# A change to a kernel

A Trainium2 kernel in raw Bass. Each change is traced through the code before it is run; then its result is given, and at the end why.

## The inputs

From the reference program:

~~~python
D_MODEL = 1024
BATCH = 1
SEQ = 2048
DEPTH = 2
DEC_BATCH = 8
DEC_SEQ = 8
PAST_LEN = 8192
PAGE_SIZE = 128
ATTN_HEADS = 8
KV_HEADS = 2
HEAD_DIM = 64
Q_PER_KV = ATTN_HEADS // KV_HEADS
ATTN_WIDTH = ATTN_HEADS * HEAD_DIM
KV_WIDTH = KV_HEADS * HEAD_DIM
WINDOW = 128
ROPE_THETA = 10000.0
HG_HEADS = 4
HG_DK = 128
HG_DV = 128
HG_KW = HG_HEADS * HG_DK
HG_VW = HG_HEADS * HG_DV
HG_CHUNK = 64
MIX_WIDTH = ATTN_WIDTH + HG_VW
IN_COLS = 2 * ATTN_WIDTH + 2 * KV_WIDTH + 2 * HG_KW + 2 * HG_VW
PLE_DIM = 256
DN_ALPHA = (2 * DEPTH) ** 0.25
DN_BETA = (8 * DEPTH) ** -0.25
NORM_EPS = 1e-5
NEG_INF = -1e30
kernel_name = 'hymba_swa_sink_hgrn2_deepnorm_decode_step'
_drawn_inputs = setup_inputs
def setup_inputs(seed: int = 0) -> dict:
    key = jax.random.key(seed)
    ks = jax.random.split(key, 20)
    cache_w = min(WINDOW, PAST_LEN)
    f32 = jnp.float32
    col_scale = jnp.concatenate([
        jnp.ones((ATTN_WIDTH + KV_WIDTH,), f32),
        jnp.full((KV_WIDTH,), DN_BETA, f32),
        jnp.ones((ATTN_WIDTH + 2 * HG_KW,), f32),
        jnp.full((HG_VW,), DN_BETA, f32),
        jnp.ones((HG_VW,), f32)])
    w_in = jax.random.normal(ks[7], (DEPTH, D_MODEL, IN_COLS), f32) * D_MODEL ** -0.5 * col_scale
    return {
        'x_prompt': jax.random.normal(ks[0], (BATCH, SEQ, D_MODEL), f32),
        'x_sample': jax.random.normal(ks[1], (DEC_BATCH, DEC_SEQ, D_MODEL), f32),
        'cache_k_win': jax.random.normal(ks[2], (DEPTH, DEC_BATCH, cache_w, KV_HEADS, HEAD_DIM), f32),
        'cache_v_win': jax.random.normal(ks[3], (DEPTH, DEC_BATCH, cache_w, KV_HEADS, HEAD_DIM), f32),
        'state_hgrn': 0.3 * jax.random.normal(ks[4], (DEPTH, DEC_BATCH, HG_HEADS, HG_DK, HG_DV), f32),
        'p_prompt': jax.random.normal(ks[5], (DEPTH, BATCH, SEQ, PLE_DIM), f32),
        'p_sample': jax.random.normal(ks[6], (DEPTH, DEC_BATCH, DEC_SEQ, PLE_DIM), f32),
        'w_in': w_in,
        'attn_sinks': 0.5 * jax.random.normal(ks[8], (DEPTH, ATTN_HEADS), f32),
        'attn_norm_g': 1.0 + 0.02 * jax.random.normal(ks[9], (DEPTH, ATTN_WIDTH), f32),
        'hg_lb_logits': 0.5 * jax.random.normal(ks[10], (DEPTH, HG_KW), f32),
        'hg_norm_g': 1.0 + 0.02 * jax.random.normal(ks[11], (DEPTH, HG_VW), f32),
        'w_out': jax.random.normal(ks[12], (DEPTH, MIX_WIDTH, D_MODEL), f32) * MIX_WIDTH ** -0.5 * DN_BETA,
        'ln_g': 1.0 + 0.02 * jax.random.normal(ks[13], (DEPTH, D_MODEL), f32),
        'ln_b': 0.02 * jax.random.normal(ks[14], (DEPTH, D_MODEL), f32),
        'w_ple_proj': jax.random.normal(ks[15], (DEPTH, PLE_DIM, D_MODEL), f32) * PLE_DIM ** -0.5,
        'w_ple_gate': jax.random.normal(ks[16], (DEPTH, D_MODEL, D_MODEL), f32) * D_MODEL ** -0.5,
    }
def setup_inputs(seed=0):
    import zlib
    import numpy as np
    out = dict(_drawn_inputs(seed))
    spreads = {}
    factors = {'attn_sinks': 8.0, 'attn_norm_g': 8.0, 'hg_norm_g': 8.0}
    for name, (base, spread) in spreads.items():
        noise = np.random.default_rng([zlib.crc32(name.encode()), seed]).standard_normal(out[name].shape)
        drawn = base * np.exp(spread * noise) if base else spread * noise
        out[name] = __import__('jax').numpy.asarray(drawn.astype(out[name].dtype))
    for name, factor in factors.items():
        out[name] = (out[name] * factor).astype(out[name].dtype)
    return out
~~~

## The kernel

This version passes the check below. Parts that the changes do not touch are left out, as marked.

~~~python
from contextlib import ExitStack
import numpy as np
import concourse.bass as bass
from concourse import mybir
F32 = mybir.dt.float32
F32R = mybir.dt.float32r
BF16 = mybir.dt.bfloat16
I32 = mybir.dt.int32
ALU = mybir.AluOpType
ACT = mybir.ActivationFunctionType
AX = mybir.AxisListType
P = 128
DEPTH = 2
D = 1024
KC = D // P
SEQ = 2048
DEC_BATCH, DEC_SEQ = 8, 8
DEC = DEC_BATCH * DEC_SEQ
NT = SEQ // P + 1
# ... lines 20 to 37 left out
LEVELS = (64, 32, 16, 8, 4, 2, 1)
NEAR = 32
NEAR_LEVELS = (16, 8, 4, 2, 1)
# ... lines 41 to 47 stand in the diff
    level_mm level_prod level_sub level_took ln_in logf_done lsig_done m_high m_in m_split max_done
    late_done mix_ps mix_st0 mix_st1 ms_done nmax_done normed o_done pT_act pT_dve pT_ps p_high p_in
    p_split ple_ps pnT_sb pv_done qT_sb qf_ps qkT_ps qkT_sb rden_done regrouped rope_mul rope_sum row_in
# ... lines 51 to 57 left out
    def __init__(self, sem, begun=0):
        self.sem, self.begun = sem, begun
    def at(self, value):
        return self.sem, value + self.begun
def following_phase(S, counts):
    return {n: Signal(signal.sem, signal.begun + counts.get(n, 0)) for n, signal in S.items()}
def wait(eng, signal, value):
    if not isinstance(value, int) or value > 0:
        eng.wait_ge(*signal.at(value))
def wait_apart(eng, passed, signal, value):
    eng.wait_ge(*signal.at(value))
    eng.sem_inc(passed.sem, 1)
# ... lines 70 to 81 left out
def counted(value, names):
    return {n: value for n in names.split()}
# ... lines 84 to 93 left out
RECURRENCE_COUNTS = {
    **counted(NT, "x_split x_high z_q z_f z_g z_v zqf_sb qf_ps act_abs act_exp act_ln qT_sb lsig_done kx_done bounds_done gap_done"),
# ... lines 96 to 102 stand in the diff
    **counted(NT, "m_high m_split mix_ps p_high p_split h_sum stats_done var_done ve_done rstd_done centred scaled h_done hT_ps"),
    **counted(NT, "h_high h_low gate_ps tanh_done ple_ps blend y_done"),
    **counted(16 * NT, "m_in row_in p_in"), "ln_in": 32, "y_st0": 16 * (PAIRS + 1), "y_st1": 16 * PAIRS,
    **counted(2 * KC + PC, "w_high w_split"), **counted(NT, "yT_ps yT_sb"), "yT_st": 16 * NT}
class Weights:
    def __init__(self, nc, name, chunks, cols, arrived, counts, rows, gain=lambda c: None, beside=(), apart=0):
        shape = [P, chunks, cols]
        self.chunks, self.arrived, self.counts, self.rows, self.gain = chunks, arrived, counts, rows, gain
        self.apart = apart
        if apart:
            self.sections = []
            with ExitStack() as space:
                for k, size in enumerate((apart, chunks - apart)):
                    shape = [P, size, cols]
                    with nc.sbuf_tensor(f"{name}_whole{k}", shape, F32) as whole:
# ... lines 118 to 121 left out
        with nc.sbuf_tensor(name + "_whole", shape, F32) as self.whole:
            pass
        with ExitStack() as space:
            self.low = space.enter_context(nc.sbuf_tensor(name + "_low", shape, F32R))
            self.high = space.enter_context(nc.sbuf_tensor(name + "_high", shape, F32R))
# ... lines 127 to 132 left out
    def parts(self, first, last):
        (_, low, high), start = (self.sections[0], 0) if last <= self.apart else (self.sections[1], self.apart)
        return high[:, first - start:last - start, :], low[:, first - start:last - start, :]
    def load(self, sp, dram, layer, first, last):
        for c in range(first, last):
            sp.dma_start(self.of(c)[0], self.rows(dram, layer, c)).then_inc(self.arrived[c], 16)
    def round(self, act, S, layer, c):
        act.wait_ge(self.arrived[c], self.counts(c, layer))
        whole, _, high = self.of(c)
        act.activation(high, whole, ACT.Copy,
                       scale=1.0 if self.gain(c) is None else self.gain(c)).then_inc(S["w_high"].sem, 1)
    def remainder(self, eng, S, c):
        whole, low, high = self.of(c)
        high = high.bitcast(F32)
# ... lines 147 to 165 left out
        self.raw = raw
        self.layer, self.dram, self.S, self.weights = layer, dram, S, weights
        self.xh, self.xl = ([weights.beside[f"{n}{k}"] for k in range(2)] for n in ("xh", "xl"))
        self.columns = {"q": slice(0, GW), "f": slice(GW, 2 * GW), "v": slice(2 * GW, 3 * GW), "g": slice(3 * GW, 4 * GW)}
        self.banks = {"q": self.Z[:, 0:512], "f": self.Z[:, 512:1024], "g": self.Z[:, 1024:1536], "v": self.Z[:, 1536:2048]}
        self.done = {"q": S["z_q"], "f": S["z_f"], "v": S["z_v"], "g": S["z_g"]}
    def load_x(self, sp, n):
        S = self.S
        sp.dma_start(self.raw[n][:, :, :], self.dram["xT0" if self.layer == 0 else "xT1"][token_tile(n)])\
            .then_inc((S["x_in0"], S["x_in1"])[n].sem, 16)
    def split_high(self, act, n):
        S = self.S
        act.wait_ge(*(S["x_in0"], S["x_in1"])[n].at(16))
        if n == 0:
            for q in range(4):
                part = act.activation(quarter(self.xh[0][:, :, :], q), strided(self.raw[0][:, :, :], q), ACT.Copy)
        else:
            part = act.activation(self.xh[n][:, :, :], self.raw[n][:, :, :], ACT.Copy)
        part.then_inc(S["x_high"].sem, 1)
    def split_low(self, eng, n):
        S = self.S
# ... lines 187 to 193 left out
        part.then_inc(S["x_split"].sem, 1)
    def project_high(self, pe, whats, c):
        S, w = self.S, self.weights
# ... lines 197 to 199 left out
        for what in whats:
# ... lines 201 to 203 left out
    def project_low(self, pe, whats, c):
        S, w = self.S, self.weights
        w.ready(pe, S, c)
        for what in whats:
            mm = pe.matmul(self.banks[what], self.xh[0][:, c, :], w.low[:, c, self.columns[what]], start=False, stop=(c == KC - 1))
            if c == KC - 1:
                mm.then_inc(self.done[what].sem, 1)
class OutputLead:
    def __init__(self, nc, layer, dram, S, weights, second):
        with nc.psum_tensor(f"o{layer}_MX", [P, D], F32) as self.MX, nc.psum_tensor(f"o{layer}_HT", [P, D], F32) as self.HT:
            pass
        with ExitStack() as space:
            def sb(name, shape, dt=F32):
                return space.enter_context(nc.sbuf_tensor(f"o{layer}_" + name, shape, dt))
            self.mraw = sb("mraw", [P, KC, P])
            mh, ml = (sb(f"{n}0", [P, KC, P], F32R) for n in ("mh", "ml"))
# ... lines 220 to 222 left out
            sb("between", [P, 24])
            self.xrow, self.ln_g, self.ln_b = sb("xrow", [P, D]), sb("ln_g", [P, D]), sb("ln_b", [P, D])
            self.mh, self.ml = ([a, sb(f"{n}1", [P, KC, P], F32R)] for n, a in (("mh", mh), ("ml", ml)))
# ... lines 226 to 229 left out
        self.layer, self.dram, self.S, self.weights = layer, dram, S, weights
        raw1, high1, low1 = second
        self.raw, self.high, self.low = (self.mraw, raw1), (mh, high1), (ml, low1)
    def load_m(self, sp, n):
        sp.dma_start(self.raw[n][:, :, :], self.dram["mixT"][n]).then_inc(self.S["m_in"].sem, 16)
# ... lines 235 to 238 left out
    def load_norm(self, sp):
        for to, name in ((self.ln_g, "ln_g"), (self.ln_b, "ln_b")):
# ... lines 241 to 250 stand in the diff
        act.activation(self.ph[:, :, :], self.praw[:, :, :], ACT.Copy).then_inc(self.S["p_high"].sem, 1)
# ... lines 252 to 255 left out
    def mix(self, pe, n, c):
        S, w = self.S, self.weights
        pe.wait_ge(*S["m_high"].at(n + 1))
        pe.wait_ge(*S["m_split"].at(n + 1))
        w.ready(pe, S, c)
        high, low = w.parts(0, KC)
# ... lines 262 to 265 left out
            mm.then_inc(S["mix_ps"].sem, 1)
class AttentionLead:
    def __init__(self, layer, dram, S, weights):
        self.layer, self.dram, self.S, self.weights = layer, dram, S, weights
        self.xh, self.xl = weights.beside["xh0"], weights.beside["xl0"]
    def load(self, sp, first, last):
        self.weights.load(sp, self.dram, self.layer, first, last)
    def round(self, act, first, last):
        for c in range(first, last):
            self.weights.round(act, self.S, self.layer, c)
    def remainder(self, dve, first, last):
        for c in range(first, last):
            self.weights.remainder(dve, self.S, c)
    def split_high(self, act, turned):
        act.activation(self.xh[:, :, :].rearrange("p c t -> p (c t)"), turned[:, :], ACT.Copy).then_inc(self.S["x_high"].sem, 1)
    def split_low(self, dve, turned):
        dve.wait_ge(*self.S["x_high"].at(1))
        dve.tensor_tensor(self.xl[:, :, :].rearrange("p c t -> p (c t)"), turned[:, :],
                          self.xh[:, :, :].bitcast(F32).rearrange("p c t -> p (c t)"), ALU.subtract)\
            .then_inc(self.S["x_split"].sem, 1)
def attention_phase(nc, block, layer, C, dram, S, weights, following, lead, given, prior):
    wh, wl = weights.high, weights.low
    with ExitStack() as ctx:
        def sb(name, shape, dt=F32):
            return ctx.enter_context(nc.sbuf_tensor(f"a{layer}_" + name, shape, dt))
        def ps(name, cols):
            return ctx.enter_context(nc.psum_tensor(f"a{layer}_" + name, [P, cols], F32))
        near = weights.beside
        xraw, xh, xl = ([near[f"{n}{k}"] for k in range(2)] for n in ("xraw", "xh", "xl"))
# ... lines 295 to 301 left out
        attnT, squared, per_row = sb("attnT", [P, 4, P]), sb("squared", [P, 4, P]), sb("per_row", [P, P])
# ... lines 303 to 316 left out
        Z = ps("Z", 1536)
# ... lines 318 to 326 left out
        own, before = slice(P, 2 * P), slice(0, P)
# ... lines 328 to 334 left out
            def store_mix(j, k):
                n = 2 * j + k
                sp.wait_ge(*S["uT_out"].at(n + 1))
                for s in range(KV):
                    for e in range(2):
                        of, to = slice(HD * s, HD * s + HD), slice(HD * e, HD * e + HD)
                        sp.dma_start(dram["mixT"][n - 1, to, 2 * s:2 * s + 2, :], mixT[k][of, e::2, :])\
                            .then_inc((S["mix_st0"], S["mix_st1"])[k].sem, 16)
# ... lines 343 to 404 left out
            def split_low(j, k):
                n = 2 * j + k
                pool.wait_ge(*S["x_high"].at(n + 1))
                wait(pool, S["z_g"], n - 1)
                pool.tensor_tensor(xl[k][:, :, :], xraw[k][:, :, :], xh[k][:, :, :].bitcast(F32),
                                   ALU.subtract).then_inc(S["x_split"].sem, 1)
# ... lines 411 to 449 left out
            def split_high(j, k):
                n = 2 * j + k
                act.wait_ge(*(S["x_in0"], S["x_in1"])[k].at(16 * j + 16))
                wait(act, S["z_g"], n - 1)
                act.activation(xh[k][:, :, :], xraw[k][:, :, :], ACT.Copy).then_inc(S["x_high"].sem, 1)
# ... lines 455 to 483 left out
                act.activation(kT[:, k, :], qkT[:, AW:QK], ACT.Copy).then_inc(S["qkT_sb"].sem, 1)
# ... lines 485 to 501 left out
                act.activation(squared[:, :, :], T[:, :], ACT.Square).then_inc(S["squared"].sem, 1)
# ... lines 503 to 540 left out
                           accum_out=ssq[:, :]).then_inc(S["squared"].sem, 1)
# ... lines 542 to 572 left out
        def _(dve):
# ... lines 574 to 592 left out
            def small_max(at, heads, sinks):
# ... lines 594 to 597 left out
                dve.tensor_tensor(sinkd[:, heads], nmax[:, heads], nsink[:, sinks], ALU.subtract)\
# ... lines 599 to 605 stand in the diff
                        else scores[:, heads, before]
# ... lines 607 to 680 left out
            dve.memset(v[1][:, :], 0.0).then_inc(S["zeroed"].sem, 1)
# ... lines 682 to 688 left out
                                     op0=ALU.is_ge, op1=ALU.add).then_inc(S["masks_done"].sem, 1)
            dve.wait_ge(*S["masks_done"].at(1))
            dve.tensor_scalar(sides[:, 1, :], sides[:, 0, :], -1.0, 1.0, ALU.mult, ALU.add).then_inc(S["masks_done"].sem, 1)
# ... lines 692 to 753 left out
        def _(pe):
# ... lines 755 to 795 left out
                t.then_inc(S["gT_ps"].sem, 1)
# ... lines 797 to 803 stand in the diff
                        for s in range(KV):
# ... lines 805 to 808 left out
                mm.then_inc(S["scores_done"].sem, 1)
# ... lines 810 to 863 left out
            mm.then_inc(S["scores_done"].sem, 1)
# ... lines 865 to 949 left out
def recurrence_phase(nc, block, layer, C, dram, S, weights, following, first_part, lead, given, prior):
    wh, wl = weights.high, weights.low
    with ExitStack() as ctx:
        def sb(name, shape, dt=F32):
            return ctx.enter_context(nc.sbuf_tensor(f"r{layer}_" + name, shape, dt))
        def ps(name, cols):
            return ctx.enter_context(nc.psum_tensor(f"r{layer}_" + name, [P, cols], F32))
# ... lines 957 to 959 left out
        xh, xl = first_part.xh, first_part.xl
# ... lines 961 to 977 left out
        Z, cols, banks = first_part.Z, first_part.columns, first_part.banks
# ... lines 979 to 982 left out
        NL = len(LEVELS)
# ... lines 984 to 990 left out
        def passed(n):
            return 0 if first(n) else NL * n + len(DEC_LEVELS) - NL
# ... lines 993 to 999 left out
        def _(sp):
# ... lines 1001 to 1003 left out
            def store_mix(n):
                sp.wait_ge(*S["uT_out"].at(n + 1))
                sp.dma_start(dram["mixT"][token_tile(n), :, GH:2 * GH, :], mixT[:, :, :]).then_inc(S["mix_st2"].sem, 16)
# ... lines 1007 to 1043 left out
            sp.wait_ge(*S["x_split"].at(NT))
            for k in range(2):
                sp.wait_ge(*sd_st[k].at(64))
# ... lines 1047 to 1065 stand in the diff
            sp.dma_start(dram["sp"][layer].rearrange("h k v -> k h v"), state[:, :, :]).then_inc(sd_st[0].sem, 16)
            store_mix(NT - 1)
        @block.gpsimd
        def _(pool):
            def split_low(n, k):
                pool.wait_ge(*S["x_high"].at(n + 1))
                wait(pool, S["z_v"], n - 1)
                pool.tensor_tensor(xl[k][:, :, :], xraw[:, :, :], xh[k][:, :, :].bitcast(F32),
                                   ALU.subtract).then_inc(S["x_split"].sem, 1)
            def level(n, l, h):
                i, at = l % 2, passed(n) + l
                pool.wait_ge(*S["level_exp"].at(at + 1))
                wait(pool, S["level_mm"], at - (1 if l else 0))
                for q_or_k, to, half in ((qT, qE[i][:, :, :].rearrange("p g (n t) -> p (g n) t", t=h), 1),
                                         (kT, halves(kE[i][:, :], h)[0], 0)):
                    op = pool.tensor_tensor(to, halves(flat(q_or_k), h)[half], halves(E[i][:, :], h)[half], ALU.mult)
                op.then_inc(S["level_prod"].sem, 1)
            def tile(n, levels):
# ... lines 1084 to 1090 left out
                if first(n):
                    pool.wait_ge(*S["ends_prod"].at(1))
                    pool.wait_ge(*S["zeroed"].at(2))
# ... lines 1094 to 1100 stand in the diff
            for zero in (near[:, :, :], A[:, :, :], kE[0][:, :], kE[1][:, :]):
# ... lines 1102 to 1104 left out
            pool.memset(resets[:, :, 0:1], 0.0).then_inc(S["zeroed"].sem, 1)
            pool.wait_ge(*prior["mix_st0"].at(64 * (PAIRS + 1)))
            pool.wait_ge(*prior["mix_st1"].at(64 * PAIRS))
            pool.wait_ge(*prior["win_st"].at(16 * (2 + 2 * DEC_BATCH + 2)))
            for zero in (u[:, :], kh[:, :, :]):
                pool.memset(zero, 0.0)
            pool.memset(ssq[:, :], 1.0).then_inc(S["zeroed"].sem, 1)
# ... lines 1112 to 1114 left out
            pool.memset(state[:, :, :], 0.0).then_inc(S["zeroed"].sem, 1)
# ... lines 1116 to 1122 left out
            with pool.Fori(2, PAIRS) as j:
# ... lines 1124 to 1126 left out
                tile(2 * j, LEVELS)
                split_low(2 * j + 2, 0)
# ... lines 1129 to 1138 stand in the diff
            def split_high(n, k):
                wait(act, S["x_in0"], 16 * n)
                wait(act, S["z_v"], n - 1)
                act.activation(xh[k][:, :, :], xraw[:, :, :], ACT.Copy).then_inc(S["x_high"].sem, 1)
            def copy_z(n):
                act.wait_ge(*S["z_f"].at(n + 1))
                wait(act, S["qf_ps"], n)
                act.activation(zqf[:, :, :], Z[:, 0:1024], ACT.Copy).then_inc(S["zqf_sb"].sem, 1)
# ... lines 1147 to 1171 left out
            def middle(n, levels, after=lambda l: None):
# ... lines 1173 to 1203 left out
                sq.then_inc(S["squared"].sem, 1)
# ... lines 1205 to 1234 left out
            def step(n, k, last=False):
# ... lines 1236 to 1251 stand in the diff
            step(1, 1)
            step(2, 0)
            with act.Fori(2, PAIRS) as j:
                step(2 * j - 1, 1)
# ... lines 1256 to 1271 stand in the diff
                dve.scalar_tensor_tensor(out=lsig[:, :, :].rearrange("p a c -> p (a c)"), in0=FG[:, :], scalar=0.0,
                                         in1=expo[:, :, :].rearrange("p a c -> p (a c)"), op0=ALU.min,
                                         op1=ALU.subtract).then_inc(S["lsig_done"].sem, 1)
                dve.wait_ge(*S["lsig_done"].at(n + 1))
                wait(dve, S["ends_prod"], n)
                wait(dve, S["diag_ps"], n)
# ... lines 1278 to 1287 left out
                                           C["log_lb"][:, g:g + 1], ALU.add, ALU.max)
# ... lines 1289 to 1294 stand in the diff
                wait(dve, S["ends_exp"], n)
                if first(n):
# ... lines 1297 to 1304 left out
            def sub_level(n, l, h):
                first, second = halves(flat(G), h)
# ... lines 1307 to 1311 left out
            def take_level(n, l, h, visited):
                src = level_bank(l)
                if h >= NEAR:
                    dve.wait_ge(*S["level_mm"].at(passed(n) + visited))
# ... lines 1316 to 1318 left out
                else:
                    mask = C["near"][:, NEAR_LEVELS.index(h), :].rearrange("p (n t) -> p n t", t=h)\
# ... lines 1321 to 1336 stand in the diff
                    sample_rows(sample)
                NLEV = len(levels)
                for l, h in enumerate(levels):
# ... lines 1340 to 1356 left out
                if first(n):
                    g8 = flat(G).rearrange("p (b t) -> p b t", t=DEC_SEQ)
                    dve.tensor_tensor(flat(kh).rearrange("p (b t) -> p b t", t=DEC_SEQ),
                                      g8[:, :, DEC_SEQ - 1:DEC_SEQ].to_broadcast([P, GW // DEC_SEQ, DEC_SEQ]), g8,
                                      ALU.subtract).then_inc(S["khx_done"].sem, 1)
                else:
                    wait(dve, S["khT_ps"], n)
# ... lines 1364 to 1369 stand in the diff
                dve.wait_ge(*S["update_ps"].at(n + 1))
# ... lines 1371 to 1385 left out
                    .then_inc(S["rows_done"].sem, 1)
# ... lines 1387 to 1393 left out
                op.then_inc(S["sd_done"].sem, 1)
# ... lines 1395 to 1404 left out
            scan.then_inc(S["dec_sum"].sem, 1)
# ... lines 1406 to 1411 left out
            def step(n, k, sample=None):
                middle(n, k, LEVELS, sample=sample)
                front(n + 1, 1 - k)
            step(1, 1)
            step(2, 0)
            for n in range(UPDATES, UPDATES + DEC_BATCH):
                step(n, n % 2, n - UPDATES)
            with dve.Fori(6, PAIRS) as j:
# ... lines 1420 to 1428 stand in the diff
        def _(pe):
            sem = {"q": S["z_q"], "f": S["z_f"], "v": S["z_v"], "g": S["z_g"]}
            used = {"q": S["qT_sb"], "f": S["kx_done"], "v": S["v_copied"], "g": S["gate_done"]}
            def project(n, k, what, first=0, last=KC):
                if first == 0:
                    pe.wait_ge(*S["x_split"].at(n + 1))
                    pe.wait_ge(*S["x_high"].at(n + 1))
                    if what == "q" and isinstance(n, int) and n == 1:
                        pe.wait_ge(*S["zqf_sb"].at(1))
                    else:
                        wait(pe, used[what], n)
# ... lines 1440 to 1445 stand in the diff
                pe.wait_ge(*S["zqf_sb"].at(n + 1))
                to = O if first(n) else banks["q"]
                for g in range(GH):
                    pe.transpose(fT[:, g, :], zqf[:, 1, g * P:(g + 1) * P], C["ident"][:, :])
                for g in range(GH):
                    t = pe.transpose(to[:, g * P:(g + 1) * P], zqf[:, 0, g * P:(g + 1) * P], C["ident"][:, :])
                t.then_inc(S["qf_ps"].sem, 1)
            def transpose_u(n):
                pe.wait_ge(*S["u_done"].at(n + 1))
                for g in range(GH):
                    t = pe.transpose(M[:, g * P:(g + 1) * P], u[:, g * P:(g + 1) * P], C["ident"][:, :])
                t.then_inc(S["uT_ps"].sem, 1)
            def level(n, l, h, sample=None):
# ... lines 1459 to 1475 left out
                mm.then_inc(S["level_mm"].sem, 1)
            def diagonal(n):
                wait(pe, S["uT_out"], n)
                for g in range(GH):
                    for r in range(0, P, NEAR):
                        mm = pe.matmul(M[r:r + NEAR, g * NEAR:(g + 1) * NEAR], kT[:, g, r:r + NEAR], qT[:, g, r:r + NEAR],
                                       start=True, stop=True)
                mm.then_inc(S["diag_ps"].sem, 1)
            def transpose_kh(n):
                pe.wait_ge(*S["ends_prod"].at(n + 1))
                pe.wait_ge(*S["near_done"].at(n + 1))
                for g in range(GH):
                    t = pe.transpose(M[:, g * P:(g + 1) * P], kh[:, g, :], C["ident"][:, :])
                t.then_inc(S["khT_ps"].sem, 1)
# ... lines 1490 to 1511 left out
                mm.then_inc(S["sd_mm"].sem, 1)
# ... lines 1513 to 1554 left out
                            mm.then_inc(S["sd_read"].sem, 1)
                        elif late_ones and g == GH - 2 and b == 3:
                            mm.then_inc(S["sd_read"].sem, 1)
# ... lines 1558 to 1582 left out
            for n in range(UPDATES, UPDATES + DEC_BATCH):
                step(n, n % 2, n - UPDATES)
            with pe.Fori(6, PAIRS) as j:
# ... lines 1586 to 1617 stand in the diff
    with ExitStack() as ctx:
        def ps(name):
            return ctx.enter_context(nc.psum_tensor(f"o{layer}_" + name, [P, D], F32))
        first = first_part
        mraw, mh, ml, praw, ph, pl, xrow, hb = first.mraw, first.mh, first.ml, first.praw, first.ph, first.pl, first.xrow, first.hb
# ... lines 1623 to 1626 left out
        MX, HT, GT, PL = first_part.MX, first_part.HT, ps("GT"), ps("PL")
        stored = (S["y_st0"], S["y_st1"])
        @block.sync
        def _(sp):
            def load_m(n):
                wait(sp, S["m_split"], n)
                sp.dma_start(mraw[:, :, :], dram["mixT"][tile_of(n)]).then_inc(S["m_in"].sem, 16)
# ... lines 1634 to 1649 left out
            def step(n, k):
                load_row(n + 2)
                load_p(n + 2)
                store_y(n, k)
                load_m(n + 3)
                if not (isinstance(n, int) and n == 0):
                    store_yT(n - 1)
# ... lines 1657 to 1680 left out
        def _(pool):
            def split_m(n, k):
                pool.wait_ge(*S["m_high"].at(n + 1))
                wait(pool, S["mix_ps"], n - 1)
                pool.tensor_tensor(ml[k][:, :, :], mraw[:, :, :], mh[k][:, :, :].bitcast(F32), ALU.subtract)\
                    .then_inc(S["m_split"].sem, 1)
            def split_p(n):
                pool.wait_ge(*S["p_high"].at(n + 1))
                wait(pool, S["ple_ps"], n)
                pool.tensor_tensor(pl[:, :, :], praw[:, :, :], ph[:, :, :].bitcast(F32), ALU.subtract)\
# ... lines 1691 to 1697 stand in the diff
            def affine(n, k):
# ... lines 1699 to 1701 left out
                pool.tensor_tensor(hb[k][:, :], hb[k][:, :], ln_b[:, :], ALU.add).then_inc(S["h_done"].sem, 1)
# ... lines 1703 to 1709 stand in the diff
                if not (isinstance(n, int) and n == 0):
                    split_m(n + 2, k)
                root(n + 1)
                affine(n + 1, 1 - k)
                split_p(n + 1)
# ... lines 1715 to 1724 left out
        def _(act):
            def split_m(n, k):
                act.wait_ge(*S["m_in"].at(16 * n + 16))
                wait(act, S["mix_ps"], n - 1)
                act.activation(mh[k][:, :, :], mraw[:, :, :], ACT.Copy).then_inc(S["m_high"].sem, 1)
# ... lines 1730 to 1733 left out
            def high_h(n):
                act.wait_ge(*S["hT_ps"].at(n + 1))
                wait(act, S["gate_ps"], n)
                act.activation(hh[:, :, :], HT[:, :], ACT.Copy).then_inc(S["h_high"].sem, 1)
# ... lines 1738 to 1741 left out
            def copy_yT(n):
                if not more:
                    return
# ... lines 1745 to 1751 stand in the diff
            for c in range(KC + 6, weights.chunks):
                weights.round(act, S, layer, c)
            def step(n, split=None):
                high_h(n)
                if split is not None:
                    split_m(*split)
                if not (isinstance(n, int) and n == 0):
                    copy_yT(n - 1)
                gate_tanh(n)
                split_p(n + 1)
# ... lines 1762 to 1789 left out
        def _(dve):
            def add_row(n, k, mixed=MX):
                dve.wait_ge(*S["mix_ps"].at(n + 1))
# ... lines 1793 to 1798 left out
            def norm(n, k):
                dve.wait_ge(*S["h_sum"].at(n + 1))
# ... lines 1801 to 1807 stand in the diff
                dve.tensor_scalar(hb[k][:, :], hb[k][:, :], mv[:, 0:1], rstd[:, 0:1], ALU.subtract, ALU.mult)\
# ... lines 1809 to 1831 left out
            def step(n, k):
                low_h(n)
                add_row(n + 1, 1 - k)
                norm(n + 1, 1 - k)
                embed(n, k)
# ... lines 1837 to 1846 left out
            if more:
                lead.remainder(dve, 4, 5)
                lead.split_low(dve, HT)
                lead.remainder(dve, 5, KC)
# ... lines 1851 to 1859 stand in the diff
                                       stop=(c == chunks - 1 and a is low))
                return mm
            halves = (slice(0, 512), slice(512, 1024))
            def mix(n, half, k):
                if half == 0:
                    pe.wait_ge(*S["m_high"].at(n + 1))
                    pe.wait_ge(*S["m_split"].at(n + 1))
                    wait(pe, S["h_sum"], 1 if isinstance(n, int) and n == 2 else n)
                mm = product((MX, halves[half]), mh[k], ml[k], mixing, KC)
                if half == 1:
                    mm.then_inc(S["mix_ps"].sem, 1)
# ... lines 1871 to 1903 left out
            def step(n, k, mixes=True):
# ... lines 1905 to 1910 left out
                    turn_y(n - 1, 1 - k)
# ... lines 1912 to 1919 stand in the diff
                pe.wait_ge(*S["w_split"].at(KC + c + 1))
                for half in halves:
# ... lines 1922 to 1924 left out
            pe.wait_ge(*S["w_split"].at(weights.chunks))
# ... lines 1926 to 1936 left out
class Constants:
    def __init__(self, C, dram, S, sb):
        self.C, self.dram, self.S = C, dram, S
        self.logits, self.top, self.e = sb("logits", [P, DEPTH, GH]), sb("c_top", [P, GH]), sb("c_e", [P, DEPTH, GH])
        self.total, self.inverse, self.lb = sb("total", [P, GH]), sb("inverse", [P, GH]), sb("lb", [P, GH])
        self.rest, self.first = sb("rest", [P, GH]), sb("first", [P, GH])
        self.bounds, self.none = sb("bounds", [P, DEPTH, 2, GH]), sb("none", [P, DEPTH, GH])
        self.done = 0
    def load(self, act):
        C, dram, S = self.C, self.dram, self.S
        act.dma_start(C["ident"][:, :], dram["ident"][:, :]).then_inc(S["const_in"].sem, 16)
        act.dma_start(C["sinks"][:, :, :], dram["sinks"][:, :, :]).then_inc(S["const_in"].sem, 16)
        act.dma_start(self.logits[:, :, :], dram["logits"][:, :, :]).then_inc(S["const_in"].sem, 16)
    def load_masks(self, sp):
        C, dram, S = self.C, self.dram, self.S
# ... lines 1952 to 1958 left out
            sp.dma_start(C["diagonal"][rows, :], dram["diagonal"][rows, rows]).then_inc(S["gains_in"].sem, 16)
# ... lines 1960 to 1978 left out
        e, total, first, lb, rest = self.e, self.total, self.first, self.lb, self.rest
# ... lines 1980 to 2002 left out
def program(nc, dram):
    with ExitStack() as ctx:
        def sb(name, shape, dt=F32):
            return ctx.enter_context(nc.sbuf_tensor(name, shape, dt))
        S = semaphores(nc, ctx, SEMAPHORES)
# ... lines 2008 to 2037 left out
        S = following_phase(S, {"gains_in": 12 * 16})
# ... lines 2039 to 2067 left out
    levels = np.zeros((P, len(LEVELS), P // 2), np.int32)
# ... lines 2069 to 2077 left out
        lead, cols = prompt.shape[:-2], prompt.shape[-1]
# ... lines 2079 to 2123 left out
~~~

## The check

Each version is built for the chip and then run in the instruction-level simulator with its race detector on. The run must end, and the outputs must be finite and agree with the reference within bounds. A version can fail by a data race, a semaphore race, a deadlock, NaN or inf, wrong values, a read of memory that it has not written, or a refusal by the build. The simulator fills memory that was never written with NaN and refuses most reads of bytes that still belong to an earlier tile.

## Change 1, to the kernel above

~~~diff
--- before.py
+++ after.py
@@ -41,7 +41,7 @@
 DEC_LEVELS = (4, 2, 1)
 UPDATES = 3
 SEMAPHORES = """
-    dec_sum pool_passed dve_passed pe_passed masks_done
+    dec_sum passed low_read masks_done
     A_done act_abs act_exp act_ln blend bounds_done kc_in centred const_dve const_exp const_in
     den_done diag_ps ends_exp ends_prod exp_done gains_in gap_done gap_exp gap_ln gate_done gate_ps
     hT_ps h_done h_high h_low h_sum k_exp kcT_ps kcT_sb khT_ps khT_sb khx_done kx_done level_exp
@@ -96,7 +96,7 @@
     **counted(NT, "gap_exp gap_ln logf_done sum_done sig_done gate_done k_exp v_copied khx_done ends_exp ends_prod near_done"),
     **counted(NT, "A_done khT_ps khT_sb diag_ps o_done update_ps squared ms_done rstd_done normed u_done uT_ps uT_out state_done"),
     **counted(len(LEVELS) * (NT - 1) + len(DEC_LEVELS), "level_sub level_exp level_prod level_mm level_took"),
-    **counted(DEC_BATCH, "rows_done sd_mm sd_done sd_read"), **counted(1, "dec_sum late_done"), "zeroed": 3,
+    **counted(DEC_BATCH, "rows_done sd_mm sd_done sd_read"), **counted(1, "dec_sum late_done low_read"), "zeroed": 3,
     **counted(96, "sd_in0 sd_in1"), **counted(32, "sd_in2 sd_in3"), "sd_st0": 80, "sd_st1": 64, "gains_in": 16, "mix_st2": 16 * NT,
     "x_in0": 16 * (NT - 1), "x_in1": 16, "w_high": KC, "w_split": KC}
 OUTPUT_COUNTS = {
@@ -241,10 +241,12 @@
             sp.dma_start(to[:, :], self.dram[name][self.layer].partition_broadcast(P)).then_inc(self.S["ln_in"].sem, 16)
     def split_high(self, act, n):
         act.wait_ge(*self.S["m_in"].at(16 * n + 16))
-        act.activation(self.high[n][:, :, :], self.raw[n][:, :, :], ACT.Copy).then_inc(self.S["m_high"].sem, 1)
+        wait(act, self.S["mix_ps"], n - 1)
+        act.activation(self.high[n % 2][:, :, :], self.raw[n % 2][:, :, :], ACT.Copy).then_inc(self.S["m_high"].sem, 1)
     def split_low(self, pool, n):
         pool.wait_ge(*self.S["m_high"].at(n + 1))
-        pool.tensor_tensor(self.low[n][:, :, :], self.raw[n][:, :, :], self.high[n][:, :, :].bitcast(F32), ALU.subtract)\
+        wait(pool, self.S["mix_ps"], n - 1)
+        pool.tensor_tensor(self.low[n % 2][:, :, :], self.raw[n % 2][:, :, :], self.high[n % 2][:, :, :].bitcast(F32), ALU.subtract)\
             .then_inc(self.S["m_split"].sem, 1)
     def split_p_high(self, act):
         act.wait_ge(*self.S["p_in"].at(16))
@@ -599,7 +601,7 @@
                     .then_inc(S["sinkd_done"].sem, 1)
             def row_max(j, k):
                 n = 2 * j + k
-                wait_apart(dve, S["dve_passed"], S["scores_done"], n + 1)
+                wait_apart(dve, S["passed"], S["scores_done"], n + 1)
                 for s in range(KV):
                     heads = slice(4 * s, 4 * s + 4)
                     beyond = never[:, :].unsqueeze(1).to_broadcast([P, 4, P]) if isinstance(n, int) and n == 1 \
@@ -797,7 +799,7 @@
             def score(j, k):
                 n = 2 * j + k
                 wait(pe, S["exp_done"], KV * n)
-                wait_apart(pe, S["pe_passed"], S["qkT_sb"], n + 1)
+                wait_apart(pe, S["passed"], S["qkT_sb"], n + 1)
                 first_key = P if k == 0 else 0
                 for i in range(4):
                     for r in (0, 64):
@@ -1047,19 +1049,22 @@
             sp.wait_ge(*S["gains_in"].at(16))
             sp.wait_ge(*S["mix_st2"].at(16 * (NT - 3)))
             lead.load_m(sp, 0)
+            sp.wait_ge(*S["z_v"].at(NT - 1))
+            sp.wait_ge(*lead.S["m_in"].at(16))
+            lead.load_m(sp, 1)
+            sp.wait_ge(*S["low_read"].at(1))
+            following.load(sp, dram, layer, 0, KC)
             store_mix(NT - 3)
-            sp.wait_ge(*S["z_v"].at(NT - 1))
-            lead.load_m(sp, 1)
             sp.wait_ge(*S["z_v"].at(NT))
-            following.load(sp, dram, layer, 0, following.chunks // 2)
+            following.load(sp, dram, layer, KC, KC + 2)
             sp.wait_ge(*S["qf_ps"].at(NT))
             sp.wait_ge(*S["sum_done"].at(NT))
             lead.load_row(sp)
             lead.load_p(sp)
             sp.wait_ge(*lead.S["m_split"].at(1))
             sp.dma_start(lead.mraw[:, :, :], lead.dram["mixT"][2]).then_inc(lead.S["m_in"].sem, 16)
+            following.load(sp, dram, layer, KC + 2, following.chunks)
             store_mix(NT - 2)
-            following.load(sp, dram, layer, following.chunks // 2, following.chunks)
             sp.wait_ge(*S["gate_done"].at(NT))
             lead.load_norm(sp)
             sp.wait_ge(*S["state_done"].at(NT))
@@ -1094,7 +1099,7 @@
                     pool.tensor_copy(late[:, :, DEC_SEQ:], later_half(qG)).then_inc(S["late_done"].sem, 1)
             def root(n):
                 wait(pool, S["u_done"], n)
-                wait_apart(pool, S["pool_passed"], S["squared"], n + 1)
+                wait_apart(pool, S["passed"], S["squared"], n + 1)
                 pool.tensor_scalar(ms[:, :], ssq[:, :], 1.0 / DK, EPS, ALU.mult, ALU.add).then_inc(S["ms_done"].sem, 1)
                 pool.wait_ge(*S["ms_done"].at(n + 1))
                 pool.tensor_tensor(rstd[:, :], ms[:, :], C["neg_half"][:, 0:GH], ALU.pow).then_inc(S["rstd_done"].sem, 1)
@@ -1129,10 +1134,11 @@
                 root(2 * j)
             tile(NT - 2, LEVELS)
             lead.split_low(pool, 0)
+            lead.split_low(pool, 1)
             root(NT - 2)
-            lead.split_low(pool, 1)
             tile(NT - 1, LEVELS)
             lead.split_p_low(pool)
+            lead.split_low(pool, 2)
             root(NT - 1)
         @block.scalar
         def _(act):
@@ -1236,16 +1242,20 @@
                 def after(l):
                     if l == 1 and last:
                         lead.split_high(act, 0)
-                    elif l == 6 and last:
-                        lead.split_high(act, 1)
                     elif l == 1:
                         split_high(n + 2, k)
                     if l == 5:
                         copy_z(n + 1)
+                        if last:
+                            following.round(act, lead.S, layer, 0)
+                            following.round(act, lead.S, layer, 1)
                 middle(n, LEVELS, after)
                 front_log(n + 1)
                 gather(n)
                 copy_khT(n)
+                if last:
+                    following.round(act, lead.S, layer, 2)
+                    lead.split_high(act, 1)
                 front_exp(n + 1)
                 squares(n)
                 copy_v(n + 1)
@@ -1256,16 +1266,20 @@
                 step(2 * j, 0)
             n = NT - 1
             step(n - 1, 1, True)
-            following.round(act, lead.S, layer, 0)
-            middle(n, LEVELS, lambda l: following.round(act, lead.S, layer, l + 1))
+            following.round(act, lead.S, layer, 3)
+            def rounds(l):
+                if l < 4:
+                    following.round(act, lead.S, layer, l + 4)
+            middle(n, LEVELS, rounds)
+            lead.split_p_high(act)
+            lead.split_high(act, 2)
             gather(n)
-            lead.split_p_high(act)
             copy_khT(n)
             squares(n)
             copy_uT(n)
         @block.vector
         def _(dve):
-            def front(n, k):
+            def front(n, k, between=lambda: None):
                 dve.wait_ge(*S["act_ln"].at(n + 1))
                 wait(dve, S["kx_done"], n)
                 wait(dve, S["gate_done"], n)
@@ -1289,6 +1303,7 @@
                 op.then_inc(S["bounds_done"].sem, 1)
                 dve.wait_ge(*S["bounds_done"].at(n + 1))
                 dve.tensor_tensor(expo[:, 0, :], expo[:, 0, :], expo[:, 1, :], ALU.subtract).then_inc(S["gap_done"].sem, 1)
+                between()
                 dve.wait_ge(*S["gap_ln"].at(n + 1))
                 dve.tensor_tensor(lsig[:, 0, :], expo[:, 1, :], expo[:, 0, :], ALU.add).then_inc(S["logf_done"].sem, 1)
                 dve.wait_ge(*S["logf_done"].at(n + 1))
@@ -1321,16 +1336,16 @@
                         .unsqueeze(1).to_broadcast([P, GH, NEAR // (2 * h), h])
                     if l:
                         dve.wait_ge(*S["level_took"].at(passed(n) + l))
-                    wait_apart(dve, S["dve_passed"], S["level_mm"], passed(n) + visited)
+                    wait_apart(dve, S["passed"], S["level_mm"], passed(n) + visited)
                     op = dve.copy_predicated(near[:, :, :].rearrange("p g (n s t) -> p g n s t", s=2, t=h)[:, :, :, 1, :], mask,
                                              src[:, 0:GH * NEAR // 2].rearrange("p (g n t) -> p g n t", g=GH, t=h))
                 op.then_inc(S["level_took"].sem, 1)
             def take_near(n, levels):
                 dve.wait_ge(*S["level_took"].at(passed(n) + len(levels)))
-                wait_apart(dve, S["dve_passed"], S["diag_ps"], n + 1)
+                wait_apart(dve, S["passed"], S["diag_ps"], n + 1)
                 dve.copy_predicated(near[:, :, :], C["diagonal"][:, :].unsqueeze(1).to_broadcast([P, GH, NEAR]),
                                     M[:, 0:GH * NEAR].rearrange("p (g t) -> p g t", g=GH)).then_inc(S["near_done"].sem, 1)
-            def middle(n, k, levels, after=lambda l: None, sample=None):
+            def middle(n, k, levels, after=lambda l: None, sample=None, taken_two=lambda: None):
                 second = isinstance(n, int) and n == 1
                 dve.wait_ge(*S["sum_done"].at(n + 1))
                 if sample is not None:
@@ -1364,6 +1379,8 @@
                     dve.tensor_tensor(kh[:, :, :], G[:, :, P - 1:P].to_broadcast([P, GH, P]), G[:, :, :],
                                       ALU.subtract).then_inc(S["khx_done"].sem, 1)
                 for l in range(NLEV - 3 if NLEV > 3 else 0, NLEV):
+                    if l == NLEV - 1:
+                        taken_two()
                     take_level(n, l, levels[l], min(l // 2 * 2 + 2, NLEV))
                 take_near(n, levels)
             def new_state(n):
@@ -1420,9 +1437,15 @@
                 step(2 * j - 1, 1)
                 step(2 * j, 0)
             n = NT - 1
-            step(n - 1, 1)
-            middle(n, 0, LEVELS, lambda l: following.remainder(dve, lead.S, l))
-            following.remainder(dve, lead.S, NL)
+            def first_two():
+                following.remainder(dve, lead.S, 0)
+                following.remainder(dve, lead.S, 1)
+            middle(n - 1, 1, LEVELS, taken_two=first_two)
+            front(n, 0, lambda: following.remainder(dve, lead.S, 2))
+            def remainders(l):
+                if l < 5:
+                    following.remainder(dve, lead.S, l + 3)
+            middle(n, 0, LEVELS, remainders)
             new_state(n)
             gated(n, 0)
         @block.tensor
@@ -1440,6 +1463,21 @@
                 c = cols[what]
                 mm = split_products(pe, banks[what], xh[k], xl[k], wh[:, :, c], wl[:, :, c],
                                     range(first, last), first == 0, last == KC)
+                if last == KC:
+                    mm.then_inc(sem[what].sem, 1)
+            def project_low(n, k, what):
+                if what == "q":
+                    pe.wait_ge(*S["x_split"].at(n + 1))
+                    pe.wait_ge(*S["x_high"].at(n + 1))
+                pe.wait_ge(*used[what].at(n))
+                for c in range(KC):
+                    mm = pe.matmul(banks[what], xh[k][:, c, :], wl[:, c, cols[what]], start=(c == 0), stop=False)
+                return mm
+            def project_high(n, k, what, first=0, last=KC):
+                for c in range(first, last):
+                    for x in (xh[k], xl[k]):
+                        mm = pe.matmul(banks[what], x[:, c, :], wh[:, c, cols[what]], start=False,
+                                       stop=(c == KC - 1 and x is xl[k]))
                 if last == KC:
                     mm.then_inc(sem[what].sem, 1)
             def transpose_qf(n):
@@ -1586,32 +1624,58 @@
                 step(2 * j - 1, 1)
                 step(2 * j, 0)
             n = NT - 1
-            step(n - 1, 1)
+            later = (n, 0)
+            for what in "qfvg":
+                mm = project_low(*later, what)
+            mm.then_inc(S["low_read"].sem, 1)
+            project_high(*later, "q", 0, 2)
+            level(n - 1, 0, LEVELS[0])
+            level(n - 1, 1, LEVELS[1])
+            project_high(*later, "q", 2, KC)
+            project_high(*later, "f", 0, 3)
+            transpose_u(n - 2)
+            level(n - 1, 2, LEVELS[2])
+            level(n - 1, 3, LEVELS[3])
+            project_high(*later, "f", 3, KC)
+            project_high(*later, "g", 0, 2)
+            level(n - 1, 4, LEVELS[4])
+            level(n - 1, 5, LEVELS[5])
+            project_high(*later, "g", 2, 4)
+            transpose_qf(n)
+            project_high(*later, "g", 4, KC)
+            level(n - 1, 6, LEVELS[6])
+            diagonal(n - 1)
+            project_high(*later, "v")
+            transpose_kh(n - 1)
+            output_and_update(n - 1)
             pe.wait_ge(*S["qT_sb"].at(NT))
             pe.wait_ge(*S["kx_done"].at(NT))
-            lead.mix(pe, 0, 0)
+            for c in range(4):
+                lead.mix(pe, 0, c)
             level(n, 0, LEVELS[0])
             level(n, 1, LEVELS[1])
             transpose_u(n - 1)
+            lead.mix(pe, 0, 4)
+            lead.mix(pe, 0, 5)
+            level(n, 2, LEVELS[2])
+            level(n, 3, LEVELS[3])
+            lead.mix(pe, 0, 6)
+            lead.mix(pe, 0, 7)
             pe.wait_ge(*S["gate_done"].at(NT))
             pe.wait_ge(*S["v_copied"].at(NT))
+            level(n, 4, LEVELS[4])
+            level(n, 5, LEVELS[5])
             lead.mix(pe, 1, 0)
-            lead.mix(pe, 0, 1)
             lead.mix(pe, 1, 1)
-            for l in (2, 4):
-                level(n, l, LEVELS[l])
-                level(n, l + 1, LEVELS[l + 1])
-                for c in (l, l + 1):
-                    lead.mix(pe, 0, c)
-                    lead.mix(pe, 1, c)
             level(n, 6, LEVELS[6])
             diagonal(n)
-            lead.mix(pe, 0, NL - 1)
+            lead.mix(pe, 1, 2)
+            lead.mix(pe, 1, 3)
             transpose_kh(n)
-            lead.mix(pe, 1, NL - 1)
+            lead.mix(pe, 1, 4)
             output_and_update(n)
-            lead.mix(pe, 0, NL)
-            lead.mix(pe, 1, NL)
+            for c in range(5, KC):
+                lead.mix(pe, 1, c)
             transpose_u(n)
 def output_phase(nc, block, layer, C, dram, S, weights, lead, first_part, prior):
     more = layer < DEPTH - 1
@@ -1691,7 +1755,7 @@
                     .then_inc(S["p_split"].sem, 1)
             def root(n):
                 wait(pool, S["centred"], n)
-                wait_apart(pool, S["pool_passed"], S["var_done"], n + 1)
+                wait_apart(pool, S["passed"], S["var_done"], n + 1)
                 pool.tensor_scalar(ve[:, :], mv[:, 1:2], 1.0, EPS, ALU.mult, ALU.add).then_inc(S["ve_done"].sem, 1)
                 pool.wait_ge(*S["ve_done"].at(n + 1))
                 pool.tensor_tensor(rstd[:, :], ve[:, :], C["neg_half"][:, 0:1], ALU.pow).then_inc(S["rstd_done"].sem, 1)
@@ -1703,7 +1767,6 @@
             root(0)
             pool.wait_ge(*S["ln_in"].at(32))
             pool.wait_ge(*prior["mix_st2"].at(16 * NT))
-            split_m(2, 0)
             pool.wait_ge(*prior["sd_st0"].at(80))
             affine(0, 0)
             def step(n, k):
@@ -1745,7 +1808,6 @@
                 act.wait_ge(*S["yT_ps"].at(n + 1))
                 wait(act, S["yT_st"], 16 * n)
                 act.activation(yT[:, :, :], HT[:, :], ACT.Copy).then_inc(S["yT_sb"].sem, 1)
-            split_m(2, 0)
             for c in range(KC, KC + 6):
                 weights.round(act, S, layer, c)
             high_h(0)
@@ -1801,7 +1863,7 @@
                 for i in range(2):
                     op = dve.bn_stats(stats[:, i, :], hb[k][:, i * 512:(i + 1) * 512])
                 op.then_inc(S["stats_done"].sem, 1)
-                wait_apart(dve, S["dve_passed"], S["stats_done"], n + 1)
+                wait_apart(dve, S["passed"], S["stats_done"], n + 1)
                 dve.bn_aggr(mv[:, :], stats[:, :, :]).then_inc(S["var_done"].sem, 1)
                 dve.wait_ge(*S["var_done"].at(n + 1))
                 dve.wait_ge(*S["rstd_done"].at(n + 1))
@@ -1851,9 +1913,9 @@
         @block.tensor
         def _(pe):
             mixing, gating, embedding = (weights.parts(*chunks) for chunks in ((0, KC), (KC, 2 * KC), (2 * KC, 2 * KC + PC)))
-            def product(out, high, low, parts, chunks):
+            def product(out, high, low, parts, chunks, first=0, last=None):
                 wh, wl = parts
-                for c in range(chunks):
+                for c in range(first, chunks if last is None else last):
                     for a, b in ((high, wh), (high, wl), (low, wh)):
                         w = b[:, c, out[1]]
                         mm = pe.matmul(out[0][:, out[1]], a[:, c, :], w, start=(c == 0 and a is high and b is wh),
@@ -1912,8 +1974,9 @@
                 gate(n)
                 ple(n)
             mix(2, 0, 0)
+            product((MX, halves[1]), mh[0], ml[0], mixing, KC, 0, 4)
             turn_h(0, 0)
-            mix(2, 1, 0)
+            product((MX, halves[1]), mh[0], ml[0], mixing, KC, 4, KC).then_inc(S["mix_ps"].sem, 1)
             pe.wait_ge(*S["h_high"].at(1))
             pe.wait_ge(*S["h_low"].at(1))
             for c in range(KC):
~~~

### Trace

1. Hunks in diff order.
   - `SEMAPHORES`: three `*_passed` names become `passed`; `low_read` is new, with count 1.
   - `OutputLead.split_high/split_low`: index `n % 2`, plus a wait on `mix_ps` at n-1.
   - `wait_apart` calls on dve, pe and pool use `S["passed"]`.
   - Sync queue: `load_m(1)` and weight chunks 0..7 move earlier, then KC..KC+2, then the rest.
   - Pool: `split_low` 1 moves before `root(NT - 2)`; `split_low` 2 is added.
   - Act: rounds 0,1 at l==5, round 2 and `split_high` 1 after `copy_khT`, rounds 3..7, `split_high` 2.
   - DVE: `between` and `taken_two` callbacks, remainders 0..7.
   - PE: `project_low`, `project_high`, unrolled tile 15, regrouped `lead.mix`.
   - Output phase: `split_m(2, 0)` removed on pool and act; the second half of `mix(2)` is cut around `turn_h`.

2. `passed`. `wait_apart` does `eng.wait_ge(...)`, then `eng.sem_inc(passed.sem, 1)`. Three engines now increment one semaphore. Could a wait be met by mixed increments? No printed line waits on `passed`; it appears only as the second argument of `wait_apart`. A per-phase base for it matters to nobody. `low_read` has one increment on PE and one wait, `S["low_read"].at(1)`, and its count of 1 carries the base to layer 1.

3. What `low_read` protects. Recurrence weights hold 8 chunks of 4·512 columns: low is 64 KiB and high is 64 KiB per partition, with `whole` placed where low lies. The output weights have section 0 of 8·1024·4 = 32 KiB low plus 32 KiB high. If both start at one address, section 0 lies exactly over the old `wl`. The placement lines are partly left out. Section 1 starts at 64 KiB, over `wh`.
   - Chunks 0..7 load after `low_read`. Chunks 8 and up load after `z_v` at NT=17.
   - `low_read` is on the last matmul of `for what in "qfvg"`, and matmuls complete in order, so every read of `wl` is over. `project_high` reads only `wh`.
   - `z_v` 17 comes from the last projection: the order is q, f, g, v. So `wh` is free when it fires.

4. PSUM accumulation. `project_low` has `start=(c == 0)` and `stop=False`; `project_high` has `start=False` throughout and stop on the last xl product. The three products per chunk are all present: xh·wl, xh·wh, xl·wh. The four groups sit in four different banks, so no first-matmul clear touches another group. Transposes of tile 16 into the q bank come after z_q and after `zqf_sb` 17, so q was copied. The g group is open then, but in bank 1024:1536. Levels and `diagonal` use other tensors (M and the level banks).

5. Can `project_low` deadlock? It waits `used[what].at(16)`: qT_sb, kx_done, v_copied and gate_done, all 16, before `level(15, 0)`.
   - v_copied 16 comes from `copy_v(15)` in act's step 14, after `squares(14)`, which needs PE's output of 14, issued earlier.
   - gate_done 16 belongs to tile 15. Its producer is left out. In the passing code PE waited for the gate of tile 16 after levels 0 and 1 only, so the gate needs at most those.
   - Without those matmuls the pool can still do products l=0 and l=1 (waits `at - 1` = passed(15)+0 for l=1); l=2 needs one level_mm. The remaining three takes of seven come after the level loop, so the first take inside it is probably around l=3. A gate placed early in `middle`, as its place beside `sig_done` suggests, is free of PE. This remains the open point.

6. Act and Sync in step 15. Sync: load_m(0), z_v 16, m_in 16, load_m(1), low_read, loads, then `store_mix(14)`. Does act need that store before round 0 at l==5? `mixT` must be free of store 13, which is waited for with `mix_st2` 16·14. `copy_uT(14)` needs `transpose_u(14)`, which PE issues after level 1 of tile 15. Round 0 needs `arrived[0]`, released by low_read. No cycle arises.

7. DVE. `taken_two` asks for w_high 2, from act at l==5 after `copy_z(16)`, which needs z_f 17; PE finishes f after level 3. `between` needs w_high 3, from round 2 after `copy_khT(15)`. That needs near_done 16 (already given by `take_near(15)`) and pool's ends_prod 16. Act's `front_log(16)` precedes it, and `gap_done` precedes `between()`. It closes.

8. Tile 16 on PE. `lead.mix(0, 0..3)` stands before level 0 and needs w_split 4, that is `remainders(0)` = remainder 3, with round 3 before act's middle. DVE at l=0 needs nothing from PE's level 0. Chunks 4,5 need remainder 5 at l=2, with round 5 at act l=1; levels 0 and 1 are issued. Chunks 6,7 need remainder 7 at l=4; pool product 2 needs one level_mm and product 3 needs two, with four issued. `transpose_u(15)` needs root(15), which pool runs before tile 16, after m_high 2; act gives that before `front_exp(16)`.

9. `m_in` counting. Load 0 is finished before load 1 (`m_in` at 16). Load 2 goes out after `m_split` 1 and `sum_done` 17. Could its increments help act's wait for 32? The Trainium skill's DMA page warns of exactly this for two DMAs on one semaphore. Act's `split_high` 1 precedes `front_exp(16)`. DVE waits `gap_ln` 17 before sum_done 17. The body of `front_exp` is left out; `gap_done` arises only after `act_ln`, which fits gap_exp and gap_ln being there. Then act has passed the 32 wait before load 2 is issued.

10. Split 2. `high[0]` is `mh`, which output uses as `mh[0]`; `raw[0]` is `mraw`, the target of load 2. Act waits m_in 48 and mix_ps 1, given by PE's `lead.mix(pe, 0, 7)`. Pool waits m_high 3 and mix_ps 1. Neither mix of tile 1 reads `mh`; it has high1 and low1. Act's `gather(16)` after split 2 delays PE only at output, past mix 0. `p_in` and load 2 need no later act work.

11. Output phase. m_high 3 and m_split 3 are met by the moved splits, and pool's `if not ... n == 0` continues with split 3. `mix(2, 0, 0)` holds the waits; the two `product` calls start only at c=0, stop at c=7, and the second returns mm for `mix_ps`. `turn_h` writes HT, not MX. Section 0 rounds total 8 and remainders 2+1+5 = 8, in order.

12. Weighing. PSUM groups, weight reuse, split 2 and the counts all close on printed lines. The riskiest new access is the DMA and rounding over `wl` during tile 15, closed by `mm.then_inc(S["low_read"].sem, 1)` with `sp.wait_ge(*S["low_read"].at(1))`. What remains is a possible hang at gate_done 16 or an `m_in` mix, both resting on unseen lines. The forecast is a pass.

Verdict before the run: it passes the check (chance of passing: 77 in 100).

### Result

The version passed the check. It also gave the right result on a Trainium2 chip.

## Why change 1 passed

A near version failed with a semaphore race:

~~~text
SemaphoreRace: Activation (I-3464) waits for semaphore $147 m_in >= 16, which can be met by SP (I-2672) (incremented it to 16) and also by SP (I-2674) (incremented it to 32): on hardware the wait may pass after either.
~~~

From that version to this one:

~~~diff
--- before.py
+++ after.py
@@ -1051,4 +1051,5 @@
             lead.load_m(sp, 0)
             sp.wait_ge(*S["z_v"].at(NT - 1))
+            sp.wait_ge(*lead.S["m_in"].at(16))
             lead.load_m(sp, 1)
             sp.wait_ge(*S["low_read"].at(1))
~~~

The easiest place to break was the shared count `m_in`. Both tile loads on the sync queue add 16 to it, and the Activation engine's `split_high` waits for `16 * n + 16`, so 16 for tile 0. In the near version only `sp.wait_ge(*S["z_v"].at(NT - 1))` stood between `lead.load_m(sp, 0)` and `lead.load_m(sp, 1)`. That wait concerns the projections and says nothing about the first load's completion. The message shows the result: Activation's wait for `m_in >= 16` could be met by SP (I-2672), which took it to 16, or by SP (I-2674), which took it to 32.

The added `sp.wait_ge(*lead.S["m_in"].at(16))` makes the queue see the first load's full 16 before it issues the second. The wait for 16 then has one possible source. The Trainium skill's page on DMA states the rule: two DMAs in flight on one semaphore can fill each other's count, because each engine posts its own increment.

The third load is held by `sp.wait_ge(*lead.S["m_split"].at(1))` and the waits before it. That it cannot meet the Activation wait for 32 is likely from the order of `split_high(act, 1)` before `front_exp(n + 1)`, whose body is left out; the pass agrees.

The trace in hindsight. The forecast was right. Step 9 decided it, with "Load 0 is finished before load 1 (`m_in` at 16)", the very line the near version lacks. Step 1 misstates one range: "weight chunks 0..7 move earlier, then KC..KC+2" should end at KC+1, since `following.load(sp, dram, layer, KC, KC + 2)` excludes its end. Steps 3, 5 and 9 leaned on left-out lines: the placement of the weights, the producer of `gate_done`, and the body of `front_exp`. Step 12 therefore says too much when it has the weight reuse close on printed lines, since step 3 itself left the placement open. The pass settles the open doubts of step 12 in the simulator, both the hang at `gate_done` 16 and the mix of `m_in` counts, and the chip run gave the right result.

To carry over. When a change moves DMA issues that share one semaphore, check for each wait on an intermediate count that the next DMA's increment cannot meet it in the earlier one's place, for instance because the next DMA is issued only after the issuing queue has waited for the earlier DMA's full increment, or after some other wait shows that this increment has arrived or that the waiting engine has already passed.
